# Expert weight streaming: four-row unit layout for the first expert matrix, paired ring places with double-size loads in the middle pairs, and new place tables

A Trainium2 kernel in raw Bass, reviewed for correctness before it was run.

## The reference

~~~python
import jax, jax.numpy as jnp
from jax import lax
import numpy as np
D_MODEL = 1024
BATCH = 1
SEQ = 256
DEPTH = 1
DEC_BATCH = 8
DEC_SEQ = 1
PAST_LEN = 2048
PAGE_SIZE = 128
D_CONV = D_MODEL // 2
CONV_GROUPS = 4
CONV_WIDTH = 3
D_REC = D_MODEL // 2
N_REC_HEADS = 4
HEAD_K = D_REC // N_REC_HEADS
HEAD_V = D_REC // N_REC_HEADS
D_MIX = D_CONV + D_REC
CHUNK = 64
N_META = 16
N_EXPERTS = 32
TOP_K = 4
D_FF = D_MODEL
SWIGLU_LIMIT = 7.0
SWIGLU_ALPHA = 1.702
EPS = 1e-5
SPLIT_SIZES = (D_CONV, D_CONV, D_CONV, D_REC, D_REC, D_REC, D_REC)
SPLIT_POINTS = tuple(int(p) for p in np.cumsum(SPLIT_SIZES)[:-1])
D_IN = sum(SPLIT_SIZES)
kernel_name = "hymba_conv_hgrn2_moe_step"
def _rmsnorm(x, g):
    xf = x.astype(jnp.float32)
    out = xf * lax.rsqrt(jnp.mean(xf * xf, axis=-1, keepdims=True) + EPS)
    return (out * g.astype(jnp.float32)).astype(x.dtype)
def _gla_chunk(S0, q, k, v, logf):
    b = jnp.cumsum(logf.astype(jnp.float32), axis=2)
    C = q.shape[2]
    causal = jnp.tril(jnp.ones((C, C), dtype=bool))
    diff = b[:, :, :, None, :] - b[:, :, None, :, :]
    decay = jnp.exp(jnp.where(causal[:, :, None], diff, -jnp.inf))
    scores = jnp.einsum('bhtk,bhsk,bhtsk->bhts', q, k, decay)
    o = (jnp.einsum('bhts,bhsv->bhtv', scores, v)
         + jnp.einsum('bhtk,bhkv->bhtv', q * jnp.exp(b), S0))
    b_last = b[:, :, -1:, :]
    S_new = (jnp.exp(b_last[:, :, 0, :])[..., None] * S0
             + jnp.einsum('bhsk,bhsv->bhkv', k * jnp.exp(b_last - b), v))
    return S_new.astype(S0.dtype), o.astype(q.dtype)
def _gla_scan(S0, q, k, v, logf, chunk):
    Bn, H, T, _ = q.shape
    n = T // chunk
    def split(a):
        return jnp.moveaxis(a.reshape(Bn, H, n, chunk, a.shape[-1]), 2, 0)
    def step(S, xs):
        return _gla_chunk(S, *xs)
    S, o = lax.scan(step, S0, (split(q), split(k), split(v), split(logf)))
    return S, jnp.moveaxis(o, 0, 2).reshape(Bn, H, T, -1)
def _token_mixers(u, conv_buf, S0, conv_w, lb, rec_gain, segments):
    Bn, T, _ = u.shape
    bg, cg, hv, q, fx, iv, og = jnp.split(u, SPLIT_POINTS, axis=-1)
    bx = bg * hv
    xp = jnp.concatenate([conv_buf.astype(bx.dtype), bx], axis=1)
    conv = sum(conv_w[j] * xp[:, j:j + T] for j in range(CONV_WIDTH))
    y_conv = cg * conv
    new_buf = xp[:, T:]
    f = lb.astype(u.dtype) + (1 - lb.astype(u.dtype)) * jax.nn.sigmoid(fx)
    logf = jnp.log(f)
    kk = 1 - f
    def heads(a, d):
        return a.reshape(Bn, T, N_REC_HEADS, d).transpose(0, 2, 1, 3)
    qh, kh, vh, lfh = heads(q, HEAD_K), heads(kk, HEAD_K), heads(iv, HEAD_V), heads(logf, HEAD_K)
    S = S0
    outs = []
    start = 0
    for length, chunk in segments:
        sl = slice(start, start + length)
        S, o = _gla_scan(S, qh[:, :, sl], kh[:, :, sl], vh[:, :, sl], lfh[:, :, sl], chunk)
        outs.append(o)
        start += length
    o = jnp.concatenate(outs, axis=2)
    of = o.astype(jnp.float32)
    o = (of * lax.rsqrt(jnp.mean(of * of, axis=-1, keepdims=True) + EPS)).astype(u.dtype)
    o = o.transpose(0, 2, 1, 3).reshape(Bn, T, D_REC)
    y_rec = o * rec_gain * jax.nn.silu(og)
    return jnp.concatenate([y_conv, y_rec], axis=-1), new_buf, S
def _moe(x, router_w, router_b, w1, b1, w2, b2):
    logits = x.astype(jnp.float32) @ router_w.astype(jnp.float32) + router_b.astype(jnp.float32)
    top_logits, top_idx = lax.top_k(logits, TOP_K)
    gates = jax.nn.softmax(top_logits, axis=-1)
    combine = jnp.einsum('tk,tke->te', gates,
                         jax.nn.one_hot(top_idx, N_EXPERTS, dtype=jnp.float32)).astype(x.dtype)
    out = jnp.zeros_like(x)
    for e in range(N_EXPERTS):
        a = x @ w1[e] + b1[e]
        glu = jnp.minimum(a[:, ::2], SWIGLU_LIMIT)
        lin = jnp.clip(a[:, 1::2], -SWIGLU_LIMIT, SWIGLU_LIMIT)
        act = glu * jax.nn.sigmoid(SWIGLU_ALPHA * glu) * (lin + 1)
        out = out + combine[:, e:e + 1] * (act @ w2[e] + b2[e])
    return out
def setup_inputs(seed: int = 0) -> dict:
    key = jax.random.key(seed)
    ks = jax.random.split(key, 20)
    f32 = jnp.float32
    nrm = lambda k, shape, s: jax.random.normal(k, shape, f32) * s
    return {
        "x_prompt": nrm(ks[0], (BATCH, SEQ, D_MODEL), 1.0),
        "x_sample": nrm(ks[1], (DEC_BATCH, DEC_SEQ, D_MODEL), 1.0),
        "state_conv": nrm(ks[2], (DEPTH, DEC_BATCH, CONV_WIDTH - 1, D_CONV), 1.0),
        "state_rec": nrm(ks[3], (DEPTH, DEC_BATCH, N_REC_HEADS, HEAD_K, HEAD_V), 0.5),
        "meta_tokens": nrm(ks[4], (N_META, D_MODEL), 1.0),
        "norm_mix": 1.0 + nrm(ks[5], (DEPTH, D_MODEL), 0.02),
        "w_in": nrm(ks[6], (DEPTH, D_MODEL, D_IN), D_MODEL ** -0.5),
        "conv_w": nrm(ks[7], (DEPTH, CONV_WIDTH, D_CONV), CONV_WIDTH ** -0.5),
        "rec_lower_bound": nrm(ks[8], (DEPTH + 1, D_REC), 0.1),
        "rec_norm": 1.0 + nrm(ks[9], (DEPTH, D_REC), 0.02),
        "w_out": nrm(ks[10], (DEPTH, D_MIX, D_MODEL), D_MIX ** -0.5),
        "norm_ffn": 1.0 + nrm(ks[11], (DEPTH, D_MODEL), 0.02),
        "router_w": nrm(ks[12], (DEPTH, D_MODEL, N_EXPERTS), D_MODEL ** -0.5),
        "router_b": nrm(ks[13], (DEPTH, N_EXPERTS), 0.01),
        "expert_w1": nrm(ks[14], (DEPTH, N_EXPERTS, D_MODEL, 2 * D_FF), D_MODEL ** -0.5),
        "expert_b1": nrm(ks[15], (DEPTH, N_EXPERTS, 2 * D_FF), 0.01),
        "expert_w2": nrm(ks[16], (DEPTH, N_EXPERTS, D_FF, D_MODEL), D_FF ** -0.5),
        "expert_b2": nrm(ks[17], (DEPTH, N_EXPERTS, D_MODEL), 0.01),
        "norm_final": 1.0 + nrm(ks[18], (D_MODEL,), 0.02),
    }
def reference(x_prompt, x_sample, state_conv, state_rec, meta_tokens, norm_mix, w_in,
              conv_w, rec_lower_bound, rec_norm, w_out, norm_ffn, router_w, router_b,
              expert_w1, expert_b1, expert_w2, expert_b2, norm_final):
    Bp = x_prompt.shape[0]
    meta = jnp.broadcast_to(meta_tokens.astype(x_prompt.dtype), (Bp, N_META, D_MODEL))
    h_p = jnp.concatenate([meta, x_prompt], axis=1)
    h_s = x_sample
    lb_all = jnp.cumsum(jax.nn.softmax(rec_lower_bound.astype(jnp.float32), axis=0), axis=0)
    conv_p_l, rec_p_l, conv_s_l, rec_s_l = [], [], [], []
    for l in range(DEPTH):
        Lp = h_p.shape[1]
        Bs, Ls = h_s.shape[0], h_s.shape[1]
        n_p = Bp * Lp
        tok = jnp.concatenate([h_p.reshape(-1, D_MODEL), h_s.reshape(-1, D_MODEL)], axis=0)
        u = _rmsnorm(tok, norm_mix[l]) @ w_in[l]
        u_p = u[:n_p].reshape(Bp, Lp, D_IN)
        u_s = u[n_p:].reshape(Bs, Ls, D_IN)
        zero_buf = jnp.zeros((Bp, CONV_WIDTH - 1, D_CONV), u.dtype)
        zero_S = jnp.zeros((Bp, N_REC_HEADS, HEAD_K, HEAD_V), u.dtype)
        y_p, cb_p, S_p = _token_mixers(u_p, zero_buf, zero_S, conv_w[l], lb_all[l], rec_norm[l],
                                       ((N_META, N_META), (Lp - N_META, CHUNK)))
        y_s, cb_s, S_s = _token_mixers(u_s, state_conv[l], state_rec[l], conv_w[l], lb_all[l],
                                       rec_norm[l], ((Ls, Ls),))
        conv_p_l.append(cb_p)
        rec_p_l.append(S_p)
        conv_s_l.append(cb_s)
        rec_s_l.append(S_s)
        mix = jnp.concatenate([y_p.reshape(-1, D_MIX), y_s.reshape(-1, D_MIX)], axis=0) @ w_out[l]
        h_p = h_p + mix[:n_p].reshape(Bp, Lp, D_MODEL)
        h_s = h_s + mix[n_p:].reshape(Bs, Ls, D_MODEL)
        if l == DEPTH - 1:
            h_p = h_p[:, N_META:]
        n_p = h_p.shape[0] * h_p.shape[1]
        tok = jnp.concatenate([h_p.reshape(-1, D_MODEL), h_s.reshape(-1, D_MODEL)], axis=0)
        ff = _moe(_rmsnorm(tok, norm_ffn[l]), router_w[l], router_b[l],
                  expert_w1[l], expert_b1[l], expert_w2[l], expert_b2[l])
        h_p = h_p + ff[:n_p].reshape(h_p.shape)
        h_s = h_s + ff[n_p:].reshape(h_s.shape)
    y_prompt = _rmsnorm(h_p, norm_final)
    y_sample = _rmsnorm(h_s, norm_final)
    new_conv_prompt = jnp.stack(conv_p_l, axis=0)
    new_rec_prompt = jnp.stack(rec_p_l, axis=0)
    new_conv_sample = jnp.stack(conv_s_l, axis=0)
    new_rec_sample = jnp.stack(rec_s_l, axis=0)
    return (y_prompt, y_sample, new_conv_prompt, new_rec_prompt, new_conv_sample, new_rec_sample)
_drawn_inputs = setup_inputs
def setup_inputs(seed=0):
    import zlib
    import numpy as np
    out = dict(_drawn_inputs(seed))
    spreads = {}
    factors = {'rec_norm': 2.934,
     'expert_b1': 8.0,
     'expert_b2': 8.0,
     'norm_final': 8.447,
     'router_b': 3.802}
    for name, (base, spread) in spreads.items():
        noise = np.random.default_rng([zlib.crc32(name.encode()), seed]).standard_normal(out[name].shape)
        drawn = base * np.exp(spread * noise) if base else spread * noise
        out[name] = __import__('jax').numpy.asarray(drawn.astype(out[name].dtype))
    for name, factor in factors.items():
        out[name] = (out[name] * factor).astype(out[name].dtype)
    return out
~~~

## The kernel before

This version passed the check below.

Parts that the change does not touch are left out, as marked.

~~~python
import concourse.bass as bass
from concourse import mybir
from contextlib import ExitStack
F32 = mybir.dt.float32
BF16 = mybir.dt.bfloat16
U32 = mybir.dt.uint32
I32 = mybir.dt.int32
ALU = mybir.AluOpType
ACT = mybir.ActivationFunctionType
AX = mybir.AxisListType
P = 128
D = 1024
KT = D // P
HALF = D // 2
NS, NM, NP = 8, 16, 256
NM_EARLY = NM - 2
S0C, P0C = NM_EARLY, NS + NM
S1C = S0C + NS
TOK = NS + NM + NP
NT = NP + NS
HEADS = 4
E = 32
TOPK = 4
CAP = 64
PASSES = -(-NT // CAP)
PAIRS = E // 2
LOADS = 12
PLACES = [0, 1, 2, 3, 8, 4, 9, 5, 6, 7, 10]
SLOTS = len(PLACES)
LATER_PLACES = [8, 4, 9, 0, 1, 2, 3, 5, 6, 7, 10, 8]
END_PLACE, JUNK_PLACE = 4, 9
LEVELS = 7
EPS = 1e-5
LIMIT = 7.0
ALPHA = 1.702
BG, CG, HV, QG, FX, IV, OG = range(7)
ORDER = [2, 0, 1]
TILE_COL = [P0C, P0C + P, 0]
TILE_ROWS = [P, P, NS + NM]
WIDE = [4 * P, 4 * P, P]
def bcast(ap, shape):
    return ap.to_broadcast(shape)
def build_step(nc, x_prompt, x_sample, state_conv, state_rec, meta_tokens, norm_mix, w_in, conv_w,
               rec_lower_bound, rec_norm, w_out, norm_ffn, router_w, router_b, expert_w1, expert_b1,
               expert_w2, expert_b2, norm_final,
               y_prompt, y_sample, new_conv_prompt, new_rec_prompt, new_conv_sample, new_rec_sample):
    ctx = ExitStack()
    with ctx:
        def sem(name):
            return ctx.enter_context(nc.semaphore(name))
        ring = ctx.enter_context(nc.sbuf_tensor("ring", [P, SLOTS, 4096], F32))
        ARENA = 11160
        mem = ctx.enter_context(nc.sbuf_tensor("mem", [P, ARENA], F32))
        top = [0]
        def take(n):
# ... lines 56 to 58 left out
            return mem[:, a:a + n]
        def lend(place, sizes):
            assert sum(sizes) <= 4096
            ends = [sum(sizes[:n + 1]) for n in range(len(sizes))]
            return [ring[:, place, end - n:end] for n, end in zip(sizes, ends)]
        ident = take(P)
        small = take(P)
# ... lines 66 to 79 left out
        bx = b1_raw[:, 0:4 * TOK]
        def cut(ap, n):
            return ap.rearrange("p (a n) -> p a n", n=n)
        def from_(ap, n, at=0):
            return mem[:, ap.offset + at:ap.offset + at + n]
        blocks3 = cut(blocks, P)
        xT3, kk3, vtok3, sog3 = cut(xT, TOK), cut(kk, 512), cut(vtok, 512), cut(sog, 512)
# ... lines 87 to 105 left out
        bound, bound_1 = bounds[:, 8:12], bounds[:, 12:16]
        gffn_q = small[:, 118:126]
        hssq_left, hbias = small[:, 126:127], small[:, 127:128]
        hi = ring[:, 6, :]
        lo = ring[:, 4, :]
        x3 = cut(hi[:, 0:3072], D)
        xn3 = cut(lo[:, 0:3072], D)
# ... lines 113 to 122 left out
        N_ALL = 8 * P + HEADS * NM
# ... lines 124 to 128 left out
        v_heads = lb2[:, 512:1024]
        def meta_runs(ap):
            return ((ap[..., 0:NM_EARLY], slice(0, S0C)), (ap[..., NM_EARLY:NM], slice(S1C, P0C)))
        def prompt(ap):
            return ap[:, 0:8 * P].rearrange("p (c h t) -> p c h t", c=2, h=HEADS)
        def metas(ap):
            return ap[:, 8 * P:N_ALL].rearrange("p (h t) -> p h t", h=HEADS)
        fS3 = cut(lb2[:, 256:256 + HEADS * NS], NS)
        ssum = kkC
# ... lines 138 to 145 left out
        H_AT = [NS, P + NS, 0]
        COPIES = 96
# ... lines 148 to 153 left out
        top8 = cut(route[:, 96:120], 8)
        idx8 = cut(route[:, 120:144].bitcast(U32), 8)
        idxf = cut(route[:, 144:168], 8)
        gate4 = cut(route[:, 168:180], TOPK)
        gsum = route[:, 180:183]
        comb3 = cut(route[:, 184:280], E)
        posm3 = cut(route[:, 280:376], E)
        iota32 = route[:, 376:408]
        iota64 = route[:, 408:472]
        stack = route[:, 472:504]
        member_b3 = cut(route[:, 504:552].bitcast(BF16), E)
        ones_b = route[:, 552:616].bitcast(BF16)
        upto_b = route[:, 616:680].bitcast(BF16)
        held_s = route[:, 680:680 + KT * NS]
        sel3 = route[0:COPIES, 744:808].bitcast(BF16).rearrange("p (e s) -> p e s", e=2)
        def halves_of(ap):
            return cut(ap.bitcast(BF16), D)
        def by_unit(ap):
            return ap.rearrange("p (j a) -> p a j", a=2)
        def in_unit(ap):
            return ap.rearrange("p (a j) -> p a j", a=2)
        def part_cols(t):
            at = (t % 2) * HALF + (t // 2) * P
            return slice(at, at + P)
        hnS = from_(vtok, 512, 2 * D).bitcast(BF16)
        combT = from_(vtok, NT, 2 * D)[COPIES:P, :]
        S_PART_AT = [0, 32, 64]
        hroot_s = small[:, 108:109]
        few_at = 2 * D
        GATED = NP + 32
        ohgT = from_(kk, GATED, few_at)
        acc_q = from_(kk, D // 4, few_at + GATED)
        zeroed = from_(kk, GATED - NT + D // 4, few_at + NT)
        mid_s = from_(kk, 512, few_at).bitcast(BF16)
        oh4 = from_(kk, 2 * P, few_at + 576).rearrange("p (i e s) -> p i e s", i=2, e=2)
        ohS3 = from_(kk, P // 2, few_at + 832).bitcast(BF16).rearrange("p (e s) -> p e s", e=2)
        ohgS3 = from_(kk, P, few_at + 896).rearrange("p (e s) -> p e s", e=2)
        xgT3 = cut(xg, P)
        w_late = from_(yT, 2 * D)
        glu, sig = [from_(yT, D, D * n) for n in range(2)]
        actT3 = cut(sig, P)
        ysb = glu
        fin3 = cut(ring[:, END_PLACE, 0:3 * D], D)
        gfin = ring[:, END_PLACE, 3 * D:4 * D]
        fin_q, gfin_q = fin3[:, 2, 0:D // 4], fin3[:, 2, D // 4:D // 2]
        squares = [ring[:, JUNK_PLACE, HALF * m:HALF * (m + 1)] for m in range(6)]
        ps = ctx.enter_context(nc.psum_tensor("ps", [P, 8, 512], F32))
        psA = ps[:, 0:4, :].rearrange("p a n -> p (a n)")
        psY = ps[:, 4:6, :].rearrange("p a n -> p (a n)")
        FS_DONE, SUMS_DONE, DECAY_DONE, KHAT_DONE, ROUTER_DONE = range(1, 6)
        GMIX_TURNED, FEW_TURNED = 1, 2
        SPREAD_DONE, GAINS_DONE, CROW_DONE = range(FEW_TURNED + KT + 1, FEW_TURNED + KT + 4)
# ... lines 206 to 209 left out
        x_in = [sem(f"x_in{i}") for i in range(3)]
        gmix_in, gain_in, crow_in, s0_in, const_in, xres_in, gffn_in, b2_in, gfin_in = [
            sem(n) for n in ("gmix_in", "gain_in", "crow_in", "s0_in", "const_in", "xres_in",
                             "gffn_in", "b2_in", "gfin_in")]
        win_in = [sem(f"win_in{g}") for g in range(7)]
        wout_in = [sem(f"wout_in{g}") for g in range(2)]
        ring_in = [sem(f"ring_in{t}") for t in range(SLOTS)]
        b1_in, b1_step, w_half = sem("b1_in"), sem("b1_step"), sem("w_half")
        half_in = [sem(f"half_in{t}") for t in range(3)]
# ... lines 219 to 248 left out
        pos_moved, oh_sb, ohg_sb, xgT_ps, xgT_sb, ohgT_ps, ohgT_sb, b1_sb = [
            sem(n) for n in ("pos_moved", "oh_sb", "ohg_sb", "xgT_ps", "xgT_sb", "ohgT_ps", "ohgT_sb",
                             "b1_sb")]
        a_ps, w_used, glu_sb, sig_sb, lin_sb, gl_sb, act_sb, actT_ps, actT_sb, y_sb = [
            sem(n) for n in ("a_ps", "w_used", "glu_sb", "sig_sb", "lin_sb", "gl_sb", "act_sb",
                             "actT_ps", "actT_sb", "y_sb")]
        rows_ps, added, fsum_ps, fin_sb = [
# ... lines 256 to 259 left out
        STEPS = [(c, l) for c in range(2) for l in range(LEVELS)]
        SCORES = []
        for s, (c, l) in enumerate(STEPS):
            SCORES += ([("diag", c)] if l == 0 else []) + [("level", s)]
        ROUNDS = [[(h, n) for h in range(HEADS)] for n in range(2)]
        OUTER_BANKS = [0, 1, 4, 7]
        F_BANKS = [6, 2, 3, 5]
        Q_BANKS = [0, 1, 4, 7]
        RIGHT_BANKS = [5, 0]
        def level(n):
            return [("score", n + 1 + n // LEVELS)]
        DIAG = [[("score", 0)], [("score", LEVELS + 1)]]
        SCHEDULE = [("rows", (IV, 0, 0))] + DIAG[0] + [("rows", (IV, 0, 1))] + level(0)
        SCHEDULE += [("rows", (IV, 1, 0)), ("khat", 0)] + level(1) + [("rows", (IV, 1, 1))] + level(2)
        SCHEDULE += [("b1", 0), ("rows", (IV, 2, 0)), ("vdiag", 0)] + level(3) + [("rows", (OG, 0, 0)), ("s0", 0)] + level(4)
        SCHEDULE += [("rows", (OG, 0, 1)), ("s0", 1)] + level(5) + [("rows", (OG, 1, 0)), ("s0", 2)] + level(6)
        SCHEDULE += [("gate", 0), ("rows", (OG, 1, 1)), ("s0", 3)] + DIAG[1] + [("rows", (OG, 2, 0))] + level(7)
        SCHEDULE += [("gate", 1), ("gate", 2), ("proj", (BG, 0)), ("outer", 0), ("proj", (HV, 0))] + level(8)
        SCHEDULE += [("proj", (BG, 1)), ("outer", 1), ("proj", (HV, 1))] + level(9)
        SCHEDULE += [("proj", (BG, 2)), ("qhat", 0), ("proj", (HV, 2))] + level(10) + [("state", 0)]
        SCHEDULE += [("proj", (BG, 3))] + level(11) + [("recur", 0), ("proj", (HV, 3))] + level(12)
        SCHEDULE += [("proj", (CG, 0))] + level(13) + [("proj", (CG, 1)), ("os", 0), ("proj", (CG, 2))]
        SCHEDULE += [("recur", 1), ("proj", (CG, 3))]
        def w_group(g):
            return w_in[0].rearrange("(t p) n -> p t n", p=P)[:, :, g * 512:(g + 1) * 512]
        def slots(a):
            return ring[:, a, :]
        w_sb = {g: cut(slots(a), 512) for g, a in {FX: 3, IV: 7, QG: 5, OG: 0, BG: 1, HV: 2, CG: 3}.items()}
        wout_left = cut(slots(5), D)
        wout_right = slots(7).rearrange("p (n t c) -> p n t c", n=2, t=4)
        def wout_at(k, half, at=slice(0, 512)):
            return wout_right[:, half, k - 4, at] if k >= 4 else wout_left[:, k, half * 512:half * 512 + 512][:, at]
        w1_v = expert_w1[0].rearrange("e (u p a) n -> e u p a n", a=2, p=P)
        w2_v = expert_w2[0].rearrange("e (u p a) n -> e u p a n", a=4, p=P)
        block = ctx.enter_context(nc.Block())
        def run_passes(eng, first, later, again=None):
            asked = []
            def ask():
                eng.wait_ge(count_step, 2)
                asked.append(eng.value_load(maxcount_i[0:1, 0:1], min_val=0, max_val=NT))
            first(0, ask)
            most, = asked
            with eng.If(most > CAP):
                if again is not None:
                    again()
                with eng.Fori(1, PASSES) as c:
                    with eng.If(most > c * CAP):
                        later(c)
        def first_pairs(eng, body, start, ask):
            for p in range(start, PAIRS):
                if p == PAIRS - 2:
                    ask()
                body(0, p, p == PAIRS - 1)
        def later_pairs(eng, c, body, start):
            with eng.Fori(start, PAIRS - 1) as p:
                body(c, p, False)
            body(c, PAIRS - 1, True)
        END = [(0, 0), (1, 0), (2, 0), (0, 1), (1, 1)]
        SUMS, RECIPS = len(END), 5
        def num(c, p):
            return c * PAIRS + p
        def rows_before(c, p):
            return c * (3 * PAIRS - 3) + (p - 1) * 3
        PIECES = {2: 2, 9: 2, SLOTS: 4, SLOTS + 1: 4, SLOTS + 3: 2}
        def place_of(g):
            return PLACES[g % SLOTS]
        def first_count(g):
            return 16 * sum(PIECES.get(g0, 1) for g0 in range(g % SLOTS, g + 1, SLOTS))
        FIRST_TOTAL = {place_of(g): first_count(g) for g in range(PAIRS * LOADS)}
        def landed(eng, c, p, j):
            if isinstance(c, int):
                g = p * LOADS + j
                eng.wait_ge(ring_in[place_of(g)], first_count(g))
                if g == SLOTS + 2:
                    eng.wait_ge(half_in[0], 16)
                return place_of(g)
            place = LATER_PLACES[j]
            uses = LATER_PLACES.count(place)
            nth = LATER_PLACES[:j].count(place)
            eng.wait_ge(ring_in[place], (c * PAIRS + p - PAIRS) * (16 * uses) + (FIRST_TOTAL[place] + 16 * nth + 16))
            return place
        @block.sync
        def _(sp):
            sp.dma_start(x3[:, 0, :], x_prompt[0, 0:P, :]).then_inc(x_in[0], 16)
            sp.dma_start(gain_rows[0:8, :], norm_mix[0].rearrange("(t p) -> t p", p=P)).then_inc(gmix_in, 16)
            sp.dma_start(x3[:, 1, :], x_prompt[0, P:2 * P, :]).then_inc(x_in[1], 16)
            sp.dma_start(w_sb[FX][:, :, 0:256], w_group(FX)[:, :, 0:256]).then_inc(win_in[FX], 16)
            sp.dma_start(gain_rows[8:20, :], conv_w[0].rearrange("j (g p) -> (j g) p", p=P)).then_inc(gain_in, 16)
            sp.dma_start(gain_rows[20:24, :], rec_norm[0].rearrange("(g p) -> g p", p=P)).then_inc(gain_in, 16)
            sp.dma_start(gain_rows[24:32, :], norm_ffn[0].rearrange("(t p) -> t p", p=P)).then_inc(gain_in, 16)
            sp.dma_start(gain_rows[32:40, :], rec_lower_bound.rearrange("a (h p) -> (a h) p", p=P)).then_inc(gain_in, 16)
            sp.dma_start(w_sb[FX][:, :, 256:512], w_group(FX)[:, :, 256:512]).then_inc(fx_in, 16)
# ... lines 352 to 354 left out
            sp.dma_start(w_sb[BG], w_group(BG)).then_inc(win_in[BG], 16)
            sp.dma_start(w_sb[HV], w_group(HV)).then_inc(win_in[HV], 16)
            sp.wait_ge(front_act, SQUARED_2)
            sp.wait_ge(front_sb, X1_SQUARED)
            sp.wait_ge(front_ps, GAINS_DONE)
            for h in range(HEADS):
                sp.dma_start(s0[:, h], state_rec[0, :, h].rearrange("b k v -> k b v")).then_inc(s0_in, 16)
            sp.wait_ge(fx_ps, HEADS)
            sp.dma_start(w_sb[CG], w_group(CG)).then_inc(win_in[CG], 16)
            wout_v = w_out[0].rearrange("(t p) n -> p t n", p=P)
            sp.wait_ge(q_ps, HEADS)
            sp.dma_start(wout_left, wout_v[:, 0:4, :]).then_inc(wout_in[0], 16)
            sp.wait_ge(iv_ps, 3)
            for n in range(2):
                sp.dma_start(wout_right[:, n], wout_v[:, 4:8, n * 512:(n + 1) * 512]).then_inc(wout_in[1], 16)
            def load(g):
                p, j = g // LOADS, g % LOADS
                load_unit(place_of(g), j, 2 * p + j % 2)
            def load_unit(place, j, e):
                if j < 8:
                    sp.dma_start(cut(ring[:, place, :], 2 * D), w1_v[e, j // 2]).then_inc(ring_in[place], 16)
                else:
                    sp.dma_start(cut(ring[:, place, :], D), w2_v[e, (j - 8) // 2]).then_inc(ring_in[place], 16)
            def load_half(g, half, signal):
                p, j = g // LOADS, g % LOADS
                e = 2 * p + j % 2
                to = ring[:, place_of(g), 2048 * half:2048 * half + 2048]
                if j < 8:
                    sp.dma_start(to, w1_v[e, j // 2, :, half]).then_inc(signal, 16)
                else:
                    sp.dma_start(cut(to, D), w2_v[e, (j - 8) // 2, :, 2 * half:2 * half + 2]).then_inc(signal, 16)
            def load_quarter(g, half, quarter):
                p, j = g // LOADS, g % LOADS
                e = 2 * p + j % 2
                at = 2048 * half + 1024 * quarter
                to = ring[:, place_of(g), at:at + 1024]
                if j < 8:
                    part = w1_v[e, j // 2, :, half, 1024 * quarter:1024 * quarter + 1024]
                else:
                    part = w2_v[e, (j - 8) // 2, :, 2 * half + quarter]
                sp.dma_start(to, part).then_inc(ring_in[place_of(g)], 16)
            sp.wait_ge(og_ps, 3)
            load(0)
            sp.wait_ge(snew_sb, 2 * HEADS)
            for h in range(HEADS):
                sp.dma_start(new_rec_sample[0, :, h].rearrange("b k v -> k b v"), s0[:, h]).then_inc(state_out, 16)
            sp.wait_ge(bg_ps, 4)
            load(1)
            sp.wait_ge(state_sb, 3)
            sp.dma_start(new_rec_prompt[0, 0].rearrange("h k v -> k h v"),
                         srec3[:, 0].rearrange("p (h v) -> p h v", h=HEADS)).then_inc(rec_out, 16)
            sp.wait_ge(hv_ps, 4)
            load_half(2, 0, ring_in[place_of(2)])
            load_half(SLOTS + 2, 1, half_in[0])
            sp.wait_ge(score_sb, len(SCORES))
            sp.wait_ge(nconv_step, 1)
            load(4)
            sp.wait_ge(os_ps, HEADS)
            sp.wait_ge(state_out, 16 * HEADS)
            load(5)
            sp.wait_ge(o_ps, 2)
            sp.wait_ge(os_sb, 1)
            sp.wait_ge(rec_out, 16)
            load(6)
            sp.wait_ge(cg_ps, 4)
            load(3)
            sp.wait_ge(yrec_sb, 3)
            load(8)
            sp.wait_ge(mixc_ps, 3)
            load(7)
            sp.wait_ge(mix_ps, 4)
            load_half(9, 0, ring_in[place_of(9)])
            sp.wait_ge(mix_ps, 6)
            load_half(9, 1, ring_in[place_of(9)])
            sp.dma_start(w_late, w1_v[0, 1, :, 1]).then_inc(ring_in[place_of(2)], 16)
            sp.wait_ge(conv_out, 32)
            sp.wait_ge(logitT_ps, 2)
            load(10)
            def load_first_pass():
                for half in range(2):
                    for quarter in range(2):
                        for e in range(2):
                            if (half, quarter) == (1, 1):
                                sp.wait_ge(w_used, e + 1)
                            else:
                                sp.wait_ge(w_half, 4 * half + 2 * quarter + e + 1)
                            load_quarter(SLOTS + e, half, quarter)
                for half in range(2):
                    for e in range(2):
                        g = SLOTS + 2 + e
                        if (e, half) == (0, 1):
                            continue
                        if half:
                            sp.wait_ge(w_used, g - SLOTS + 1)
                        else:
                            sp.wait_ge(w_half, 6 + e + 1)
                        load_half(g, half, ring_in[place_of(g)])
                in_pieces = PAIRS * LOADS - 6
                for g in range(SLOTS + 4, in_pieces):
                    sp.wait_ge(w_used, g - SLOTS + 1)
                    load(g)
                for g0 in range(in_pieces, PAIRS * LOADS, 2):
                    for g in (g0, g0 + 1):
                        sp.wait_ge(w_used, g - SLOTS + 1)
                        load_half(g, 0, ring_in[place_of(g)])
                    if g0 < PAIRS * LOADS - 2:
                        for g in (g0, g0 + 1):
                            load_half(g, 1, half_in[(g0 - in_pieces) // 2])
                for t, signal in ((2, half_in[2]), (3, step_in)):
                    for e in range(2):
                        sp.dma_start(ring[:, place_of(PAIRS * LOADS - 2 + e), t * D:(t + 1) * D],
                                     w2_v[E - 2 + e, 1, :, t]).then_inc(signal, 16)
            def load_later(c, p, last):
                for j in range(LOADS):
                    place = LATER_PLACES[j]
                    users = [m for m in range(LOADS) if LATER_PLACES[m] == place]
                    if j == users[0]:
                        sp.wait_ge(w_used, (c * PAIRS + p - 1) * LOADS + users[-1] + 1)
                    else:
                        sp.wait_ge(w_used, (c * PAIRS + p) * LOADS + users[0] + 1)
                    load_unit(place, j, p * 2 + j % 2)
            def load_end(c):
                sp.wait_ge(w_used, (c * PAIRS + PAIRS - 1) * LOADS + 2)
                sp.dma_start(gfin, norm_final.unsqueeze(0).to_broadcast([P, D])).then_inc(gfin_in, 16)
                for g in range(4):
# ... lines 480 to 510 left out
                sp.wait_ge(out_done, c * 128 + 128)
                sp.sem_inc(stored, 1)
            run_passes(sp, first_pass, later_pass, again)
            sp.wait_ge(out_done, 128)
        @block.gpsimd
        def _(pool):
            linked = [0]
            def link(ins):
                linked[0] += 1
                ins.then_inc(pool_link, 1)
                pool.wait_ge(pool_link, linked[0])
            def keep(ap, op, base, chan, pattern, fill=0.0):
                return pool.affine_select(out=ap, in_=ap, compare_op=op, fill=fill, base=base,
                                          pattern=pattern, channel_multiplier=chan)
            pool.memset(ident, 0.0)
            link(pool.memset(small, 0.0))
            pool.memset(eps_col, EPS)
            link(pool.memset(ones, 1.0))
            pool.dma_start(gffn_q.rearrange("p (u a) -> p u a", a=2),
                           norm_ffn[0].rearrange("(u q a) -> q u a", a=2, q=P)).then_inc(gffn_in, 16)
            keep(ident, ALU.not_equal, 0, 1, [[-1, P]], 1.0).then_inc(ident_sb, 1)
            pool.memset(blocks, 1.0)
            link(pool.memset(chain, 1.0))
            pool.memset(chain[:, 0:8 * P:P], 0.0)
            pool.memset(chain[:, 8 * P::NM], 0.0)
            pool.memset(qS3[:, :, 0:S0C], 0.0)
            pool.memset(kS3[:, :, NS + NM:32], 0.0).then_inc(pool_const, 1)
            halves = []
            for l in range(LEVELS):
                h = 1 << l
                nb = P // (2 * h)
                bl_l = blocks3[:, l].rearrange("p (m a i) -> p m a i", a=2, i=h)
                halves.append((h, nb, bl_l))
            for h, nb, bl_l in halves:
                keep(bl_l[:, :, 1], ALU.is_ge, 0, 1, [[-2 * h, nb], [0, h]])
                last = pool.memset(bl_l[:, :, 0], 0.0)
            link(last)
            for h, nb, bl_l in halves:
# ... lines 549 to 556 left out
            pool.wait_ge(fx_ps, 1)
            for part in range(3):
                pool.dma_start(b1_raw[32 * part:32 * part + 32, :], expert_b1[0]).then_inc(b1_in, 16)
            pool.wait_ge(state_ps, 3)
            pool.wait_ge(outer_ps, len(ROUNDS))
            pool.wait_ge(score_sb, len(SCORES))
            for i in range(2):
                pool.dma_start(h3[:, i], x_prompt[0, i * P:(i + 1) * P, :]).then_inc(xres_in, 16)
# ... lines 565 to 599 left out
        def _(act):
# ... lines 601 to 659 left out
            def exps(n):
                c, l = STEPS[n]
                act.wait_ge(diff_sb, n + 1)
                for half in range(2):
                    part = ex3[:, n % 2].rearrange("p (m a i) -> p m a i", a=2, i=1 << l)[:, :, half]
                    last = act.activation(part, part, ACT.Exp, scale=(-1.0, 1.0)[half])
                last.then_inc(exp_sb, 1)
            exps(0)
# ... lines 668 to 672 left out
            for what, a in SCHEDULE:
# ... lines 674 to 704 left out
                if what == "khat":
# ... lines 706 to 710 left out
                    act.activation(kk_meta[:, 0:P], ps[:, 4, 0:P], ACT.Copy, scale=meta_row).then_inc(khatT_sb, 1)
                if what == "score" and SCORES[a][0] == "level" and SCORES[a][1] + 2 < len(STEPS):
                    exps(SCORES[a][1] + 2)
                if what == "recur":
# ... lines 715 to 724 left out
            def root_of(nth, i, bias):
                r = [P, P, NS][i]
                to = hroot_s if i == 2 else hrstd[:, i:i + 1]
                act.activation(to[0:r], hssq[0:r, i:i + 1], ACT.Sqrt, bias=bias[0:r],
                               scale=1.0 / D).then_inc(root_sb, 1)
            act.wait_ge(h_sb, 1)
# ... lines 731 to 767 left out
            def copy_xgT(n, half):
                act.wait_ge(xgT_ps, n * 2 + half + 1)
                for q in range(4):
                    last = act.activation(xgT3[:, 4 * half + q], ps[:, 4 + half, q * P:(q + 1) * P], ACT.Copy,
                                          scale=gffn_q[:, 4 * half + q:4 * half + q + 1])
                last.then_inc(xgT_sb, 1)
            def pair(c, p, last):
# ... lines 775 to 799 left out
                for half in range(2):
# ... lines 801 to 803 left out
                    else:
                        act.wait_ge(w_used, n * LOADS + LOADS)
                    act.activation(ysb[:, at], psY[:, at], ACT.Copy).then_inc(y_sb, 1)
            def finish(c, first=False):
# ... lines 808 to 837 left out
            def first_pass(c, ask):
                act.wait_ge(gffn_in, 16)
                act.wait_ge(xgT_ps, 1)
                for t in range(4):
                    moved = act.activation(xgT3[:, t], ps[:, 6, t * P:(t + 1) * P], ACT.Copy,
                                           scale=gffn_q[:, t:t + 1])
                    if t < 3:
                        moved.then_inc(xgT0_act, 1)
# ... lines 846 to 852 left out
            def later_pass(c):
                for half in range(2):
                    copy_xgT(c * PAIRS, half)
                later_pairs(act, c, pair, 0)
                finish(c)
            run_passes(act, first_pass, later_pass)
        @block.vector
        def _(dve):
# ... lines 861 to 904 left out
            raw = gains[:, 32:40].rearrange("p (a h) -> p a h", a=2)
            link(dve.tensor_tensor(bound, raw[:, 0], raw[:, 1], ALU.max))
            dve.tensor_tensor(bounds[:, 0:8].rearrange("p (a h) -> p a h", a=2), raw,
                              bcast(bound.unsqueeze(1), [P, 2, HEADS]), ALU.subtract).then_inc(lb_step, 1)
# ... lines 909 to 938 left out
            dve.wait_ge(prep_sb, SUMS_DONE)
            by_block = [cut(ap[:, 0:8 * P], P) for ap in (decay, sums)]
            dve.tensor_tensor(by_block[0], bcast(by_block[1][:, :, P - 1:P], [P, 8, P]), by_block[1], ALU.subtract)
            dve.tensor_tensor(metas(decay), bcast(metas(sums)[:, :, NM - 1:NM], [P, HEADS, NM]), metas(sums),
                              ALU.subtract).then_inc(prep_sb, 1)
            def diff(n):
                c, l = STEPS[n]
                if n >= 2:
                    dve.wait_ge(wl_sb, n - 1)
                at = lambda ap: ap.rearrange("p (m i) -> p m i", i=2 << l)
                b = at(sums3[:, c])
                dve.tensor_tensor(at(ex3[:, n % 2]), b, bcast(b[:, :, (1 << l) - 1:1 << l], list(b.shape)), ALU.subtract)\
                    .then_inc(diff_sb, 1)
            def weigh(n):
                c, l = STEPS[n]
                split = lambda ap, half: ap.rearrange("p (m a i) -> p m a i", a=2, i=1 << l)[:, :, half]
                dve.wait_ge(exp_sb, n + 1)
                for half, side in enumerate((kkC3, qC3)):
                    last = dve.tensor_tensor(split(wl3[:, n % 2], half), split(ex3[:, n % 2], half),
                                             split(side[:, c], half), ALU.mult)
                last.then_inc(wl_sb, 1)
            diff(0)
# ... lines 961 to 973 left out
            for what, a in SCHEDULE:
# ... lines 975 to 1018 left out
                if what == "score":
                    kind, n = SCORES[a]
                    if kind == "level" and n + 2 < len(STEPS):
                        diff(n + 2)
                    if kind == "level" and n + 1 < len(STEPS):
                        weigh(n + 1)
                    dve.wait_ge(score_ps, a + 1)
# ... lines 1026 to 1076 left out
            for c in range(2):
                by_head = lambda ap: ap.rearrange("p (h v) -> p h v", h=HEADS)
                link(dve.tensor_tensor(by_head(ex3[:, c]), by_head(ps[:, c, :]),
                                       bcast(orstd[:, 4 * c:4 * c + 4].unsqueeze(2), [P, HEADS, P]), ALU.mult))
# ... lines 1081 to 1100 left out
            def add_mix(i, half):
                at = slice(half * HALF, (half + 1) * HALF)
                dve.wait_ge(mix_ps, 2 + 2 * i + half)
                dve.tensor_tensor(h3[:, i, at], h3[:, i, at], ps[:, (6, 4)[i] + half, :], ALU.add).then_inc(h_sb, 1)
            def right_quarter(quarter):
                return slice(quarter * HALF // 2, (quarter + 1) * HALF // 2)
            def add_right(quarter):
                right = h3[:, 1, HALF:D][:, right_quarter(quarter)]
                dve.wait_ge(mix_ps, 5 + quarter)
                dve.tensor_tensor(right, right, ps[:, RIGHT_BANKS[quarter], 0:HALF // 2], ALU.add).then_inc(h_sb, 1)
            def turned_right(quarter):
                dve.wait_ge(hT_ps, 4 + quarter)
                dve.tensor_copy(hT3[:, 4 + 2 * quarter:6 + 2 * quarter, P + NS:NT],
                                ps[:, 3, right_quarter(quarter)].rearrange("p (t b) -> p t b", t=2)).then_inc(hT_dve, 1)
            def mark(ins):
                linked[0] += 1
# ... lines 1117 to 1121 left out
            def best_of(i):
                r = [P, P, COPIES][i]
                return dve.max(top8[0:r, i], logits3[0:r, i])
            def best_at(i):
                r = [P, P, COPIES][i]
# ... lines 1127 to 1221 left out
            def finish(c, first=False):
# ... lines 1223 to 1251 left out
                final(0, 0)
                if not first:
                    final(0, 1)
                recip(1)
# ... lines 1256 to 1263 left out
            def pair(c, p, last, adds=True, first=False):
# ... lines 1265 to 1275 left out
                def clip(half):
# ... lines 1277 to 1279 left out
                    else:
                        dve.wait_ge(w_used, n * LOADS + 8)
                    dve.tensor_scalar(glu[:, at], psA[:, half * D:(half + 1) * D:2], LIMIT, None, ALU.min)\
                        .then_inc(glu_sb, 1)
# ... lines 1284 to 1313 left out
            def first_pass(c, ask):
                dve.wait_ge(gffn_in, 16)
                dve.wait_ge(xgT_ps, 2)
                for q in range(4):
# ... lines 1318 to 1328 left out
                shape = [P, 3, TOPK, E]
                dve.wait_ge(w_used, 3)
                link(dve.tensor_tensor(eq_gates, bcast(iota32.unsqueeze(1).unsqueeze(1), shape),
                                       bcast(idxf[:, :, 0:TOPK].unsqueeze(3), shape), ALU.is_equal))
# ... lines 1333 to 1345 left out
            def later_pass(c):
                dve.wait_ge(stored, c)
                dve.wait_ge(ohgT_ps, c * PAIRS)
                dve.tensor_scalar(posm3, posm3, -float(CAP), None, ALU.add).then_inc(pos_moved, 1)
                dve.wait_ge(pos_moved, c)
# ... lines 1351 to 1356 left out
        def _(pe):
# ... lines 1358 to 1432 left out
            for what, a in SCHEDULE:
# ... lines 1434 to 1523 left out
                if what == "os":
                    pe.wait_ge(score_sb, len(SCORES))
                    for h in range(HEADS):
                        for n in range(2):
# ... lines 1528 to 1537 left out
            def mix(i, first, halves=(0, 1), steps=range(4)):
# ... lines 1539 to 1543 left out
                return last
            def mix_right(quarter, steps):
                at = slice(quarter * HALF // 2, (quarter + 1) * HALF // 2)
                for k in steps:
# ... lines 1548 to 1597 left out
            POS_ORDER = [2, 0, 1]
# ... lines 1599 to 1718 left out
            def end_rows(c):
                for n, (m, half) in enumerate(END):
                    if n == 0:
                        pe.wait_ge(y_sb, (c + 1) * (2 * PAIRS) - 1)
                    if n == 2:
                        pe.wait_ge(y_sb, (c + 1) * (2 * PAIRS))
                        for g in range(4):
                            last = mm(ps[32 * g:32 * g + 32, 6, 0:D // 4], ohgT[:, NP:GATED],
# ... lines 1727 to 1743 left out
            def pair(c, p, last, adds=True, first=False):
# ... lines 1745 to 1766 left out
                for t, banks in order:
# ... lines 1768 to 1781 left out
                    for b in banks:
                        for e in range(2):
# ... lines 1784 to 1787 left out
                            if t % 2 and b == 3:
                                done.then_inc(w_used, 1)
                            if first and (t, b) in ((0, 1), (0, 3), (1, 1), (2, 3)):
                                done.then_inc(w_half, 1)
# ... lines 1792 to 1817 left out
                for v in range(2):
# ... lines 1819 to 1822 left out
                    for part in range(2 if split else 1):
# ... lines 1824 to 1831 left out
                        for half, t in order:
# ... lines 1833 to 1836 left out
                            for e in range(2):
# ... lines 1838 to 1842 left out
                                if half and t == 3:
                                    done.then_inc(w_used, 1)
                            if v and (half, t) == (0, 3):
                                done.then_inc(b_ps, 1)
# ... lines 1847 to 1856 left out
INPUTS = ["x_prompt", "x_sample", "state_conv", "state_rec", "meta_tokens", "norm_mix", "w_in", "conv_w",
          "rec_lower_bound", "rec_norm", "w_out", "norm_ffn", "router_w", "router_b", "expert_w1", "expert_b1",
          "expert_w2", "expert_b2", "norm_final"]
OUTPUT_SHAPES = [(1, NP, D), (NS, 1, D), (1, 1, 2, HALF), (1, 1, HEADS, P, P), (1, NS, 2, HALF),
                 (1, NS, HEADS, P, P)]
def kernel(**inputs):
# ... lines 1863 to 1867 left out
    for name in INPUTS:
        a = np.ascontiguousarray(inputs[name])
        arrays[f"in_{name}"] = a
        args.append(nc.dram_tensor(f"in_{name}", a.shape, mybir.dt.from_np(a.dtype), kind="ExternalInput").ap())
    for i, shape in enumerate(OUTPUT_SHAPES):
        args.append(nc.dram_tensor(f"out_{i}", shape, F32, kind="ExternalOutput").ap())
# ... lines 1874 to 1877 left out
~~~

## The change

The first expert matrix is regrouped so that one partition holds four consecutive rows per unit. One DMA can then bring 32 KiB per partition into two neighbouring ring places. Pairs 6 to 12 load w1 this way. The later pairs keep single loads but use the same paired places, and in the first pass the `ring_in` waits, and from g = 15 on the loads' `w_used` waits, come from tables built by walking the loads in order. Normalised rows, gains and column slices are regrouped to match, and the end buffers move to a place the stream no longer uses.

~~~diff
--- before.py
+++ after.py
@@ -26,10 +26,12 @@
 PAIRS = E // 2
 LOADS = 12
 PLACES = [0, 1, 2, 3, 8, 4, 9, 5, 6, 7, 10]
 SLOTS = len(PLACES)
-LATER_PLACES = [8, 4, 9, 0, 1, 2, 3, 5, 6, 7, 10, 8]
-END_PLACE, JUNK_PLACE = 4, 9
+WIDE_FROM, WIDE_TO = 6, 13
+DOUBLES = [(6, 7), (0, 1), (2, 3), (8, 9), (4, 5)]
+LATER_PLACES = [4, 5, 6, 7, 0, 1, 2, 3, 8, 9, 4, 5]
+END_PLACE, JUNK_PLACE = 10, 9
 LEVELS = 7
 EPS = 1e-5
 LIMIT = 7.0
 ALPHA = 1.702
@@ -168,13 +170,13 @@
         sel3 = route[0:COPIES, 744:808].bitcast(BF16).rearrange("p (e s) -> p e s", e=2)
         def halves_of(ap):
             return cut(ap.bitcast(BF16), D)
         def by_unit(ap):
-            return ap.rearrange("p (j a) -> p a j", a=2)
+            return ap.rearrange("p (j a) -> p a j", a=4)
         def in_unit(ap):
-            return ap.rearrange("p (a j) -> p a j", a=2)
+            return ap.rearrange("p (a j) -> p a j", a=4)
         def part_cols(t):
-            at = (t % 2) * HALF + (t // 2) * P
+            at = (t % 4) * (D // 4) + (t // 4) * P
             return slice(at, at + P)
         hnS = from_(vtok, 512, 2 * D).bitcast(BF16)
         combT = from_(vtok, NT, 2 * D)[COPIES:P, :]
         S_PART_AT = [0, 32, 64]
@@ -288,9 +290,9 @@
         wout_left = cut(slots(5), D)
         wout_right = slots(7).rearrange("p (n t c) -> p n t c", n=2, t=4)
         def wout_at(k, half, at=slice(0, 512)):
             return wout_right[:, half, k - 4, at] if k >= 4 else wout_left[:, k, half * 512:half * 512 + 512][:, at]
-        w1_v = expert_w1[0].rearrange("e (u p a) n -> e u p a n", a=2, p=P)
+        w1_v = expert_w1[0].rearrange("e (u p a) n -> e u p a n", a=4, p=P)
         w2_v = expert_w2[0].rearrange("e (u p a) n -> e u p a n", a=4, p=P)
         block = ctx.enter_context(nc.Block())
         def run_passes(eng, first, later, again=None):
             asked = []
@@ -320,17 +322,37 @@
             return c * PAIRS + p
         def rows_before(c, p):
             return c * (3 * PAIRS - 3) + (p - 1) * 3
         PIECES = {2: 2, 9: 2, SLOTS: 4, SLOTS + 1: 4, SLOTS + 3: 2}
+        WIDE_AT = WIDE_FROM * LOADS
+        WIDE_END = WIDE_TO * LOADS
+        def is_wide(g):
+            return WIDE_AT <= g < WIDE_END and g % LOADS < 8
         def place_of(g):
-            return PLACES[g % SLOTS]
-        def first_count(g):
-            return 16 * sum(PIECES.get(g0, 1) for g0 in range(g % SLOTS, g + 1, SLOTS))
-        FIRST_TOTAL = {place_of(g): first_count(g) for g in range(PAIRS * LOADS)}
+            if g < WIDE_AT:
+                return PLACES[g % SLOTS]
+            p, j = g // LOADS, g % LOADS
+            if is_wide(g):
+                turn, side = 4 * (j // 8) + 2 * (j // 4) + j % 2, j // 2 % 2
+            else:
+                turn, side = j // 2, j % 2
+            return DOUBLES[((p - WIDE_FROM) * (LOADS // 2) + turn) % len(DOUBLES)][side]
+        def signal_of(g):
+            return place_of(g - 2) if is_wide(g) and g % 4 >= 2 else place_of(g)
+        totals = {place: 0 for place in range(SLOTS)}
+        held_by = {}
+        COUNT, FREED = {}, {}
+        for g in range(PAIRS * LOADS):
+            if not (is_wide(g) and g % 4 >= 2):
+                totals[place_of(g)] += 16 * PIECES.get(g, 1)
+            COUNT[g] = totals[signal_of(g)]
+            FREED[g] = held_by.get(place_of(g), -1) + 1
+            held_by[place_of(g)] = g
+        FIRST_TOTAL = dict(totals)
         def landed(eng, c, p, j):
             if isinstance(c, int):
                 g = p * LOADS + j
-                eng.wait_ge(ring_in[place_of(g)], first_count(g))
+                eng.wait_ge(ring_in[signal_of(g)], COUNT[g])
                 if g == SLOTS + 2:
                     eng.wait_ge(half_in[0], 16)
                 return place_of(g)
             place = LATER_PLACES[j]
@@ -369,28 +391,36 @@
                 sp.dma_start(wout_right[:, n], wout_v[:, 4:8, n * 512:(n + 1) * 512]).then_inc(wout_in[1], 16)
             def load(g):
                 p, j = g // LOADS, g % LOADS
                 load_unit(place_of(g), j, 2 * p + j % 2)
+            def w1_rows(e, j):
+                u, at = j // 4, 2 * (j // 2 % 2)
+                return w1_v[e, u, :, at:at + 2]
+            def load_wide(g):
+                p, j = g // LOADS, g % LOADS
+                place = place_of(g)
+                both = ring[:, place:place + 2, :].rearrange("p s n -> p (s n)")
+                sp.dma_start(cut(both, 2 * D), w1_v[2 * p + j % 2, j // 4]).then_inc(ring_in[place], 16)
             def load_unit(place, j, e):
                 if j < 8:
-                    sp.dma_start(cut(ring[:, place, :], 2 * D), w1_v[e, j // 2]).then_inc(ring_in[place], 16)
+                    sp.dma_start(cut(ring[:, place, :], 2 * D), w1_rows(e, j)).then_inc(ring_in[place], 16)
                 else:
                     sp.dma_start(cut(ring[:, place, :], D), w2_v[e, (j - 8) // 2]).then_inc(ring_in[place], 16)
             def load_half(g, half, signal):
                 p, j = g // LOADS, g % LOADS
                 e = 2 * p + j % 2
                 to = ring[:, place_of(g), 2048 * half:2048 * half + 2048]
                 if j < 8:
-                    sp.dma_start(to, w1_v[e, j // 2, :, half]).then_inc(signal, 16)
+                    sp.dma_start(to, w1_rows(e, j)[:, half]).then_inc(signal, 16)
                 else:
                     sp.dma_start(cut(to, D), w2_v[e, (j - 8) // 2, :, 2 * half:2 * half + 2]).then_inc(signal, 16)
             def load_quarter(g, half, quarter):
                 p, j = g // LOADS, g % LOADS
                 e = 2 * p + j % 2
                 at = 2048 * half + 1024 * quarter
                 to = ring[:, place_of(g), at:at + 1024]
                 if j < 8:
-                    part = w1_v[e, j // 2, :, half, 1024 * quarter:1024 * quarter + 1024]
+                    part = w1_rows(e, j)[:, half, 1024 * quarter:1024 * quarter + 1024]
                 else:
                     part = w2_v[e, (j - 8) // 2, :, 2 * half + quarter]
                 sp.dma_start(to, part).then_inc(ring_in[place_of(g)], 16)
             sp.wait_ge(og_ps, 3)
@@ -425,9 +455,9 @@
             sp.wait_ge(mix_ps, 4)
             load_half(9, 0, ring_in[place_of(9)])
             sp.wait_ge(mix_ps, 6)
             load_half(9, 1, ring_in[place_of(9)])
-            sp.dma_start(w_late, w1_v[0, 1, :, 1]).then_inc(ring_in[place_of(2)], 16)
+            sp.dma_start(w_late, w1_rows(0, 2)[:, 1]).then_inc(ring_in[place_of(2)], 16)
             sp.wait_ge(conv_out, 32)
             sp.wait_ge(logitT_ps, 2)
             load(10)
             def load_first_pass():
@@ -449,14 +479,25 @@
                         else:
                             sp.wait_ge(w_half, 6 + e + 1)
                         load_half(g, half, ring_in[place_of(g)])
                 in_pieces = PAIRS * LOADS - 6
-                for g in range(SLOTS + 4, in_pieces):
-                    sp.wait_ge(w_used, g - SLOTS + 1)
+                for g in range(SLOTS + 4, WIDE_AT):
+                    sp.wait_ge(w_used, FREED[g])
+                    load(g)
+                for p in range(WIDE_FROM, WIDE_TO):
+                    for j in (0, 1, 4, 5):
+                        g = p * LOADS + j
+                        sp.wait_ge(w_used, max(FREED[g], FREED[g + 2]))
+                        load_wide(g)
+                    for j in range(8, LOADS):
+                        sp.wait_ge(w_used, FREED[p * LOADS + j])
+                        load(p * LOADS + j)
+                for g in range(WIDE_END, in_pieces):
+                    sp.wait_ge(w_used, FREED[g])
                     load(g)
                 for g0 in range(in_pieces, PAIRS * LOADS, 2):
                     for g in (g0, g0 + 1):
-                        sp.wait_ge(w_used, g - SLOTS + 1)
+                        sp.wait_ge(w_used, FREED[g])
                         load_half(g, 0, ring_in[place_of(g)])
                     if g0 < PAIRS * LOADS - 2:
                         for g in (g0, g0 + 1):
                             load_half(g, 1, half_in[(g0 - in_pieces) // 2])
@@ -525,10 +566,10 @@
             pool.memset(ident, 0.0)
             link(pool.memset(small, 0.0))
             pool.memset(eps_col, EPS)
             link(pool.memset(ones, 1.0))
-            pool.dma_start(gffn_q.rearrange("p (u a) -> p u a", a=2),
-                           norm_ffn[0].rearrange("(u q a) -> q u a", a=2, q=P)).then_inc(gffn_in, 16)
+            pool.dma_start(gffn_q.rearrange("p (u a) -> p u a", a=4),
+                           norm_ffn[0].rearrange("(u q a) -> q u a", a=4, q=P)).then_inc(gffn_in, 16)
             keep(ident, ALU.not_equal, 0, 1, [[-1, P]], 1.0).then_inc(ident_sb, 1)
             pool.memset(blocks, 1.0)
             link(pool.memset(chain, 1.0))
             pool.memset(chain[:, 0:8 * P:P], 0.0)
~~~

## The check

The check is the build for the chip, then a run in the instruction-level simulator with its race detector on. The run must end, and the outputs must be finite and agree with the reference within bounds. The ways it can end:

A. it passes
B. a data race: two accesses to the same memory (SBUF, PSUM or DRAM) that nothing orders, a PSUM bank conflict among them
C. a semaphore race: a wait that different increments can meet, or an increment or clear that is not ordered with a wait and can change what the wait sees
D. deadlock or hang: instructions wait on each other for ever, whether the build finds the cycle, the simulator stops, or the run times out
E. NaN or inf turns up in an output or on the way
F. wrong values: finite, but they differ from the reference by more than the check allows
G. a read of memory that was never written or still holds another tile's data, or an access out of bounds
H. the build refuses the kernel: no space, an operand or instruction that the hardware rules do not allow, or a check of the builder such as low-precision accumulation
I. the chip stops the program with an error

## The review, before the run

**Layout of the contraction.** `w1_v` now maps row `u*512 + p*4 + a`, with u in 0..1.
- Load j carries `u = j//4` and rows `2*(j//2%2)` and the next one. Step t of a pair uses load `2*(t//2)+e`, half `t%2`, so t = 4u + a.
- `part_cols(t)` gives `(t%4)*256 + (t//4)*128`, which is where `in_unit`/`by_unit` with a=4 put column `4*(128u+p)+a`. Its largest end is 896+128 = 1024.
- `gffn_q` column u*4+a is also t.
- `w_late` takes `w1_rows(0, 2)[:, 1]`: u=0, a=3, so t=3 as before.
- `w2_v` already had a=4 and is untouched.

**Wide loads.** `DOUBLES` holds only neighbouring places. For j = 0, 1, 4, 5 the side is 0, and j+2 has the same turn on side 1. The destination `cut(both, 2 * D)` is [128, 4, 2048], the same as `w1_v[e, u]`. The second place therefore receives rows a=2 and a=3, which loads j+2 read.

**Handover at g=72.** Places are last held as 9:61, 5:62, 6:63, 7:64, 10:65, 0:66, 1:67, 2:68, 3:69, 8:70, 4:71.
- The wide waits become 65, 68, 70 and 71.
- Loads 80 to 83 wait for 72, 63, 73 and 75.
- For g from 11 to 71, `FREED[g]` equals the old `g - SLOTS + 1`.

**Steady state and deadlock.** Turn T reuses the double of turn T-5.
- A wide turn's larger load needs at most turn T-4 to have been loaded. In pair 7, for example, g=84 waits for 76, and everything through 75 is already issued.
- Pair 13 starts with waits 146 and 148, for loads 145 and 147.
- The tail waits are 177, 178, 179, 180, 181 and 182.
- SP never waits for a use that depends on a load behind it in its own queue.

**`ring_in` counts.** A wide DMA adds 16 to the first place's semaphore only. The table skips `g % 4 >= 2`, and 12 is a multiple of 4, so this agrees with j. `COUNT[g]` for the second half equals that of g-2.
- A subtle case is g=74. Load 82 may raise `ring_in[6]` before PE waits for 74.
- Load 82 is issued only after `w_used` reaches 73, when the wide DMA had landed in full. The threshold for 74 cannot be met by load 82 in the wide DMA's stead, and load 82 writes only place 6.
- Two unordered DMAs never raise one semaphore towards an intermediate threshold here.
- The pieces for g = 2, 9, 11, 12 and 14 keep their counts, and g=13 still uses `half_in[0]`.

**End buffers.** Place 10 is last used by g=65, so `gfin` after `w_used >= 182` and `fin3` are clear of the stream.
- `JUNK_PLACE = 9` now holds g=189, a w2 load of the last pair with v=0.
- PE reads it before the v=1 matmul that raises `b_ps`. The ACT copy into `ysb`, the end rows and the final sums of squares should all follow that. The lines that write `squares` are not shown, but sums of finished rows need the end rows, and these need at least the last pair's first `y_sb`.

**Later passes.** The last first-pass pair uses 4,5,6,7,0,1,2,3,8,9,4,5, exactly `LATER_PLACES`. `FIRST_TOTAL` covers the skipped increments. About 33 tokens per expert are expected against CAP = 64, so this branch should not run.

**Build rules and numerics.** The wide row is 32 KiB contiguous on both sides. SBUF size is unchanged. Only the order of fp32 sums changes.

**Least trusted place.** The unseen callers of `by_unit` and `in_unit` come first. If one splits work as `[:, half]` or with fixed 256-column slices, a=4 would leave columns out or mismatch shapes. Both helpers and `part_cols` change together, and a full-width copy needs no caller change. The junk place comes second.

Chances: A 78%, B 6%, C 3%, D 2%, E 1%, F 5%, G 1%, H 3%, I 1%.

Forecast: A.

## The result

The version passed the check. It also gave the right result on a Trainium2 chip.

## Which parts matter

Each of these was run through the same check:

- the change without its part at lines 429 to 454 (from `sp.dma_start(w_late, w1_v[0, 1, :, 1]).then_inc(ring_in[place_of(2)], `) of the kernel before: failed with a data race ("RaceCondition: Single-core race (core 0) / WRITE(ring) without proper synchronization with prior op WRITE(ring) that updates ring_in6 to 96, but this WRITE only waited on ring_in6 >= 80. Both are SDMA packets (numbered per (queue, engine) ring, over the whole run, in the order their producers registered them): prior is packets on HWDGE queue of SP (qSPDynamicHW) engines 0,1,2,3,4,5,6,7,8,9,10,11,12,13,14,15 (#100 on engine 0); current is packets on HWDGE queue of SP (qSPDynamicHW) engines 0,1,2,3,4,5,6,7,8,9,10,11,12,13,14,15 (#109 on engine 0): same rin")
- the change without its part at lines 458 to 530 (from `sp.wait_ge(w_used, g - SLOTS + 1)`) of the kernel before: failed with a data race ("RaceCondition: Single-core race (core 0) / WRITE(ring) without proper synchronization with prior op WRITE(ring) that updates ring_in2 to 304, but this WRITE only waited on ring_in2 >= 288. Both are SDMA packets (numbered per (queue, engine) ring, over the whole run, in the order their producers registered them): prior is packets on HWDGE queue of SP (qSPDynamicHW) engines 0,1,2,3,4,5,6,7,8,9,10,11,12,13,14,15 (#185 on engine 0); current is packets on HWDGE queue of SP (qSPDynamicHW) engines 0,1,2,3,4,5,6,7,8,9,10,11,12,13,14,15 (#195 on engine 0): same r")

## Why

**Freeing of places at the switch to the new tables.** This is the riskiest spot, and a run shows that the old wait is too early here.
- Below `WIDE_AT` = 72 the places go round eleven deep, so from g=11 on `g - SLOTS + 1` equals `FREED[g]`. At g=72 that stops: `place_of(72)` is `DOUBLES[0][0]` = 6, last held by g=63, and g+2 = 74 takes place 7, last held by g=64.
- The line `sp.wait_ge(w_used, max(FREED[g], FREED[g + 2]))` therefore waits for 65. The old rule gives 72 − 11 + 1 = 62.
- Without the part at lines 429 to 454, the old loop stands: it issues no wide load, so g=72 is a single load that needs 64 and waits for 62. The tool reports a write that "only waited on ring_in6 >= 80" against a prior write "that updates ring_in6 to 96". Place 6 is loaded once each for g = 8, 19, 30, 41, 52 and 63, so 96 is g=63. The next load for place 6 is g=72.
- Waiting for `FREED[g]` alone would give 64 and leave place 7 open under g=64 (not run).

**Freeing of places at the tail.**
- Ten places are in use there, so the old formula is one too low. g=186 goes to place 2, last held by g=176. `sp.wait_ge(w_used, FREED[g])` asks for 177; the old rule asks for 176.
- Without the part at lines 458 to 530, the tool reports "ring_in2 to 304" against "ring_in2 >= 288". Counting place 2 through the pieces, the wide loads and the later turns gives 304 at g=176 and 320 at g=186.

**Landing of a wide load.**
- One DMA fills two places and raises only the first place's semaphore.
- `signal_of` sends wide loads with `g % 4 >= 2` to that semaphore, and the walk adds nothing for them. `COUNT[72]` and `COUNT[74]` are both 112 on `ring_in[6]`.
- Load 82 raises the same semaphore to 128. It waits for `FREED[82]` = 73, so 72 has been used and the wide DMA has landed whole. It cannot supply a missing count for 74.
- Had the tables counted a wide load on the second place's semaphore too, its reader would have waited for an increment that the DMA does not give (not run).

**Issue order.** Wide loads go out as j = 0, 1, 4, 5, then 8 to 11, which is turn order. Every load a wait depends on is therefore earlier in SP's queue. The run ended, which agrees.

**End buffers.** In the new tables the last pair puts g=190 in place 4. `END_PLACE` left at 4 would have put `gfin` on top of that load (not run). Place 10 last holds g=65, and `load_end` waits for 182 in the first pass.

**Row grouping.** `w1_v`, `by_unit`, `in_unit`, `part_cols`, `w1_rows` and `gffn_q` all take four rows per unit, so step t = 4u + a means the same row everywhere. The passing values support this.

**Not settled.** The first failed run also issued no wide loads and kept the old `w_late` source, which under a=4 names row 512 + 4p + 1 instead of 4p + 3. The second also kept the old `gffn_q` grouping. Both stopped on a race, so neither shows what those lines do alone. Whether any expert exceeded `CAP`, and so whether the later passes ran, is not shown. The order around `squares` in place 9 rests on lines left out and on the clean detector.

## On a chip

The result states that this version also gave the right values on a Trainium2 chip, so the open question of DMA timing was met by at least one real run. The Trainium skill's "DMA: Bandwidth & Descriptors" says that the engines of one DMA finish independently and that only the full count means the data has landed; the code waits for full cumulative counts. Whether the wide loads made it faster is not shown.

## The review in hindsight

The forecast was right. The step that decided it was working out the waits at the handover and at the tail as numbers: "The wide waits become 65, 68, 70 and 71" and "The tail waits are 177, 178, 179, 180, 181 and 182". Those two places are exactly where the versions with a part left out raced: the old rule gives 62 for the first load, and 176 for the first tail load.

It also picked out a semaphore case that looks dangerous, load 82 raising `ring_in[6]` before the reader waits for 74, and closed it with `w_used` reaching 73.

It put its least trust in the unseen callers of `by_unit` and `in_unit`. Nothing went wrong there, and those lines are left out, so the caution was fair. The sentence on the junk place says the `ysb` copy, the end rows and the sums of squares "should all follow" PE's read; that was a presumption about hidden lines, marked as such, and the result did not contradict it.

## What to carry to other kernels

When a ring of buffers changes its depth or its order of places, recompute the wait of every load from the switch on, tail loops included, from who last held the place. A formula such as `g - SLOTS + 1` is exact only while each load takes the place held `SLOTS` loads before. Here it gives 62 at the switch, where the wide load needs 65 and the single load that ran in its stead needs 64, and it is one short at the tail; both runs raced. When one DMA fills several places, its wait must take the latest release among them, and the tables must count it only on the one semaphore it raises.
